# A change to a kernel

A Trainium2 kernel in Tile. Each change is traced through the code before it is run; then its result is given, and at the end why.

## The inputs

From the reference program:

~~~python
D_MODEL = 1024
BATCH = 1
SEQ = 1024
DEPTH = 1
DEC_BATCH = 8
DEC_SEQ = 8
PAST_LEN = 512
PAGE_SIZE = 128
N_BRANCH = 4
MIX_W = D_MODEL // 4
SB_HEADS = 4
SB_HD = MIX_W // SB_HEADS
SB_BLOCK = 128
SB_BIAS_INIT = -7.0
CONV_W = 3
RW_HD = 64
RW_HEADS = MIX_W // RW_HD
RW_DECAY_LORA = 32
RW_A_LORA = 32
RW_G_LORA = 64
RW_COLS = 3 * MIX_W + RW_DECAY_LORA + RW_A_LORA + RW_G_LORA
RW_GN_EPS = 64e-5
CHUNK = 128
SGU_GROUPS = 4
SGU_GD = MIX_W // SGU_GROUPS
N_MEM = 256
X_HEADS = 4
X_HD = D_MODEL // X_HEADS
D_FF = 4 * D_MODEL
ALPHA = (2 * DEPTH) ** 0.25
BETA = (8 * DEPTH) ** -0.25
LN_EPS = 1e-5
OFF_B = 3 * MIX_W
OFF_C = 6 * MIX_W
OFF_D = OFF_C + RW_COLS
IN_COLS = OFF_D + 2 * MIX_W
kernel_name = 'stickbreak_conv_rwkv7_sgu_hybrid_step'
~~~

The reference program's inputs, by name, type and shape:

~~~text
x_prompt: float32 [1, 1024, 1024]
x_sample: float32 [8, 8, 1024]
mem_prompt: float32 [1, 256, 1024]
cache_k: float32 [1, 40, 128, 4, 64]
cache_v: float32 [1, 40, 128, 4, 64]
page_table: int32 [8, 4]
cache_mem_k: float32 [1, 8, 256, 4, 256]
cache_mem_v: float32 [1, 8, 256, 4, 256]
state_conv: float32 [1, 8, 2, 256]
state_wkv: float32 [1, 8, 4, 64, 64]
state_shift: float32 [1, 8, 896]
w_in: float32 [1, 1024, 2944]
sb_bias: float32 [1, 4]
w_gate: float32 [1, 1024, 4096]
b_gate: float32 [1, 4096]
w_branch: float32 [1, 4, 256, 1024]
w_o: float32 [1, 1024, 1024]
conv_w: float32 [1, 3, 256]
rw_mu: float32 [1, 896]
rw_w0: float32 [1, 256]
rw_w2: float32 [1, 32, 256]
rw_a0: float32 [1, 256]
rw_a2: float32 [1, 32, 256]
rw_g2: float32 [1, 64, 256]
rw_kk: float32 [1, 256]
rw_ka: float32 [1, 256]
rw_rk: float32 [1, 4, 64]
rw_gn_g: float32 [1, 256]
rw_gn_b: float32 [1, 256]
sgu_ln_g: float32 [1, 256]
sgu_ln_b: float32 [1, 256]
sgu_ws: float32 [1, 4, 128, 128]
sgu_b: float32 [1, 4, 128]
w_mq: float32 [1, 1024, 1024]
w_mk: float32 [1, 1024, 1024]
w_mv: float32 [1, 1024, 1024]
w_mo: float32 [1, 1024, 1024]
w_up: float32 [1, 1024, 4096]
w_down: float32 [1, 4096, 1024]
ln1_g: float32 [1, 1024]
ln1_b: float32 [1, 1024]
ln2_g: float32 [1, 1024]
ln2_b: float32 [1, 1024]
ln3_g: float32 [1, 1024]
ln3_b: float32 [1, 1024]
~~~

## The kernel

This version passes the check below. Parts that the changes do not touch are left out, as marked.

~~~python
from contextlib import ExitStack
import numpy as np
import concourse.bass as bass
import concourse.tile as tile
from concourse import mybir
F32 = mybir.dt.float32
F32R = mybir.dt.float32r
I32 = mybir.dt.int32
AF = mybir.ActivationFunctionType
ALU = mybir.AluOpType
AX = mybir.AxisListType
PSUM = bass.MemoryType.PSUM
DRAM = bass.MemoryType.DRAM
T = 1088
NP = 1024
CH = ((0, 384), (384, 384), (768, 320))
DEC = float(np.exp(-0.5))
ALPHA = float(2.0 ** 0.25)
C_BG, C_CONV, C_MU, C_W0, C_A0, C_KK, C_KA, C_RK, C_GNG, C_GNB, C_SB = 0, 32, 38, 45, 47, 49, 51, 53, 55, 57, 59
NVEC = 63
CTEMPS = 7
ABUFS = 4
EARLY, LATE = (1, 3), (2, 0)
HR = (slice(0, 64), slice(64, 128))
# ... lines 25 to 30 stand in the diff
        self.ctx, self.tc, self.nc, self.I, self.O, self.dbg = ctx, tc, tc.nc, I, O, dbg
        self.wk2 = False
    def pool(self, name, bufs=1, **kw):
        if kw.get("space") is not DRAM:
            kw["reuse_waits"] = "tile"
        return self.tc.tile_pool(name=name, bufs=bufs, **kw)
    def g(self, name, shape=None, pool=None, dtype=F32):
        return (pool or self.gp).tile(shape or [128, 1152], dtype, name=name, tag="g")
    def mm_ps(self, name="mm"):
        self.mmi += 1
        return self.mmp[self.mmi % len(self.mmp)].tile([128, 512], F32, name=name, tag="mm")
    def wk_ps(self, name="wk", tag="wk"):
        return self.psw.tile([128, 512], F32, name=name, tag=tag, bufs=2 if tag == "wk" and self.wk2 else None)
    def act_tables(self, *after):
        ld = self.nc.scalar.preload_act_table_set("natural_log_exp_and_others")
        for a in after:
            self.tc.add_manual_dep(ld.ins, a.ins.name, mybir.DependencyInfo(mybir.DependencyClass.NoSync, mybir.DependencyReason.DATA),
                                   reason="the functions before it are in another set")
    def split_w(self, src, eng=None, pool=None):
        nc = self.nc
        if pool:
            ph, pl = pool
        else:
            self.wi += 1
            ph, pl = self.wp[self.wi % len(self.wp)]
        raw = self.wraw.tile([128, 1024], F32, name="wraw", tag="raw")
        nc.sync.dma_start(raw, src)
        hi = ph.tile([128, 1024], F32R, name="whi", tag="hi")
        lo = pl.tile([128, 1024], F32R, name="wlo", tag="lo")
        nc.scalar.copy(hi, raw)
        (eng or self.lo_eng).tensor_sub(lo, raw, hi.bitcast(F32))
        return hi, lo
    def gemm_b(self, ps, n, w, x, kts=8, first=True, last=True):
        nc = self.nc
        steps = []
        for kt in range(kts):
            (wh, wl), (xh, xl) = w(kt), x(kt)
            steps += [(wh, xh), (wh, xl), (wl, xh)]
        for i, (a, b) in enumerate(steps):
            nc.tensor.matmul(ps[:, :n], a, b, start=first and i == 0, stop=last and i == len(steps) - 1)
    def gemm_a(self, ps, n, t, act, w, kts=8):
        nc = self.nc
        steps = []
        for kt in range(kts):
            ah, al = act(kt, t)
            wh, wl = w(kt)
            steps += [(ah, wh), (ah, wl)] if t == 8 else [(ah, wh), (al, wh), (ah, wl)]
        for i, (a, b) in enumerate(steps):
            nc.tensor.matmul(ps[:, :n], a, b, start=i == 0, stop=i == len(steps) - 1)
    @staticmethod
    def chunk_act(hi, lo):
        def f(kt, t):
            c, o = (2, 256) if t == 8 else (t // 3, (t % 3) * 128)
            return hi[c][:, kt, o:o + 128], (None if t == 8 else lo[c][:, kt, o:o + 128])
        return f
    def split_act(self, ps, hi, lo, c, kt, off, n):
        nc = self.nc
        nc.scalar.copy(hi[c][:, kt, off:off + n], ps)
        nc.vector.tensor_sub(lo[c][:, kt, off:off + n], ps, hi[c][:, kt, off:off + n].bitcast(F32))
        e = off + n
        if c == 2 and e == 320:
            nc.vector.tensor_copy(hi[2][:, kt, 320:384], lo[2][:, kt, 256:320].bitcast(F32))
    def run(self):
        tc, nc, I, O = self.tc, self.nc, self.I, self.O
# ... lines 95 to 103 left out
        vec = self.vec = const.tile([128, NVEC], F32, name="vec")
        eps = self.eps = const.tile([128, 4], F32, name="eps")
        self.ap = ctx.enter_context(self.pool("act", side="right"))
        self.xhi, self.xlo = self.new_act()
        self.xact = self.chunk_act(self.xhi, self.xlo)
        nc.sync.dma_start(vec, I["vec"])
        nc.sync.dma_start(ident, I["ident"])
        nc.vector.memset(eps[:, 0:1], 1e-5)
        nc.vector.memset(eps[:, 1:2], 64e-5)
        nc.vector.memset(eps[:, 2:3], 1.0)
        self.hC = self.dr.tile([128, 7, 1097], F32, name="hC")
        self.hD = self.dr.tile([128, 9, 512], F32, name="hD")
        self.qk = self.dr.tile([4, 128, T], F32, name="qk")
        self.vA = self.dr.tile([2, 128, 1152], F32, name="vA")
        self.br = [self.dr.tile([2, 128, T], F32, name=f"br{i}") for i in range(4)]
        self.early = {i: self.dr.tile([8, 128, T], F32, name=f"gate{i}") for i in EARLY}
        self.mkv = self.dr.tile([2, 128, 2048], F32, name="mkv")
        self.bonus = self.dr.tile([128, 2, T], F32, name="bonus")
# ... lines 122 to 145 left out
        self.fill(None)
# ... lines 147 to 150 left out
        self.xp = s_m.enter_context(self.pool("mixs", 8))
        self.pw = s_m.enter_context(self.pool("pw"))
        self.sp = s_m.enter_context(self.pool("prod"))
        self.mp = s_m.enter_context(self.pool("brp", 8))
# ... lines 155 to 160 left out
        self.rest(act, w)
    def fill(self, step):
        for _ in range(UNITS[step] if step else 1000):
            if next(self.units, None) is None:
                break
    def fillers(self):
        groups = self.groups()
        load, run = next(groups)
        w = load()
        while run:
            units = run(w)
            yield next(units)
            load, run_next = next(groups, (None, None))
            w = load and load()
            for u in units:
                yield u
            run = run_next
        next(groups, None)
    def groups(self):
        yield from self.h_d()
# ... lines 181 to 192 stand in the diff
                    if m:
                        yield m
            yield None, None
    def load_x(self, c):
        nc, I = self.nc, self.I
        n = CH[c][1]
        for k in range(8):
            rv = self.ct("xraw").rearrange("p r n -> p (r n)")[:, :n]
            nc.sync.dma_start(rv, I[f"x{c}"][:, k, :])
            nc.scalar.copy(self.xhi[c][:, k, :n], rv)
            nc.vector.tensor_sub(self.xlo[c][:, k, :n], rv, self.xhi[c][:, k, :n].bitcast(F32))
        if c == 2:
            nc.vector.tensor_copy(self.xhi[2][:, :, 320:384], self.xlo[2][:, :, 256:320].bitcast(F32))
    def h_tile(self, src, chunks=(0, 1, 2), w=None):
        hi, lo = w or self.split_w(src)
        for c in chunks:
            c0, n = CH[c]
            ps = self.mm_ps()
            self.gemm_b(ps, n, lambda kt: (hi[:, kt * 128:kt * 128 + 128], lo[:, kt * 128:kt * 128 + 128]),
                        lambda kt: (self.xhi[c][:, kt, :n], self.xlo[c][:, kt, :n]))
            yield c, c0, n, ps
    def h_a(self):
        nc, I, O = self.nc, self.I, self.O
        def tile(m):
            def run(w):
                st = self.g("stA", pool=self.db)
                for c, c0, n, ps in self.h_tile(None, w=w):
                    nc.scalar.copy(st[:, c0:c0 + n], ps[:, :n])
                    if c < 2:
                        yield 1
                nc.gpsimd.dma_start(self.qk[m], st[:, :T])
                if m >= 2:
                    nc.gpsimd.dma_start(O["kT"][m - 2], st[:, :T])
                yield 1
            return lambda: self.split_w(I["w_in"][7 + m]), run
        def values(w):
            wv = lambda kt: tuple(a[:, (kt % 4) * 256:(kt % 4) * 256 + 256] for a in w[kt // 4])
            st = [self.g("stv", [128, 9, 128], self.db) for _ in range(2)]
            for t in range(9):
                ps = self.mm_ps()
                self.gemm_a(ps, 256, t, self.xact, wv)
                for pr in range(2):
                    p = ps[:, pr * 128:pr * 128 + 128]
                    if t < 8:
                        nc.scalar.copy(st[pr][:, t, :], p)
                    else:
                        nc.vector.memset(st[pr][64:128, 8, :], 0.0)
                        nc.scalar.copy(st[pr][0:64, 8, :], p[64:128])
# ... lines 241 to 249 left out
        yield lambda: [self.split_w(I["w_v"][j]) for j in range(2)], values
    def sb_chunk(self, ps, w, bias, carry, mask):
        nc = self.nc
        z, e = (self.ab.tile([128, 512], F32, name=x, tag=x) for x in ("z", "e"))
        nc.scalar.activation(z[:, :w], ps, AF.Identity, scale=0.125, bias=bias)
# ... lines 255 to 258 left out
        nc.scalar.activation(e[:, :w], e[:, :w], AF.Exp)
        nc.scalar.activation(e[:, :w], e[:, :w], AF.Ln, bias=self.eps[:, 2:3])
# ... lines 261 to 264 left out
        nc.vector.tensor_tensor_scan(rev, rev, rev, carry if carry is not None else 0.0, op0=ALU.add, op1=ALU.max)
        nc.vector.tensor_sub(z[:, :w], z[:, :w], e[:, :w])
        nc.scalar.activation(z[:, :w], z[:, :w], AF.Exp)
        return z, e
    def branch_a(self, ca):
        nc, I = self.nc, self.I
# ... lines 271 to 276 left out
        nc.vector.tensor_scalar(ptf[:, 0:32], ptf[:, 0:32], 128.0, am[:, 512:513], op0=ALU.mult, op1=ALU.add)
        nc.vector.tensor_scalar(ptf[:, 32:40], ptf[:, 32:40], 32.0, am[:, 513:514], op0=ALU.mult, op1=ALU.add)
# ... lines 279 to 281 left out
        for pr in range(2):
            qs = ca.tile([128, 64], F32, name="qs", tag="qs", bufs=2)
            nc.sync.dma_start(qs, self.qk[pr][:, NP:T])
# ... lines 285 to 290 left out
            nc.sync.dma_start(kv[:, 0:64], self.qk[2 + pr][:, NP:T])
# ... lines 292 to 295 left out
            own.append((qb, kv, qc.rearrange("p s r -> p (s r)")))
        bias = ca.tile([128, 1], F32, name="sbb")
        nc.vector.tensor_mul(bias, self.vec[:, C_SB:C_SB + 1], am[:, 514:515])
        for h in range(1, 4):
            nc.vector.scalar_tensor_tensor(bias, self.vec[:, C_SB + h:C_SB + h + 1], am[:, 514 + h:515 + h], bias, op0=ALU.mult, op1=ALU.add)
        wP = ca.tile([128, 4, 8, 2, 16], F32, name="wP")
        nc.gpsimd.memset(wP, 0.0)
        K, V, Q = {}, {}, {}
        def raw(src, n):
            t = self.ab.tile([128, 512], F32, name="zr", tag="z")[:, :2 * n].rearrange("p (h n) -> p h n", n=n)
            for r in HR:
                nc.sync.dma_start(t[r], src.rearrange("(h e) n -> e h n", h=2))
            return t
        def keys(pr, ob):
            for q in range(2):
                c0 = 512 * ob + 256 * q
                t = raw(self.qk[2 + pr][:, c0:c0 + 256], 256)
                if q == 0:
                    K[pr, ob] = [self.gp.tile([128, 512], F32R, name="k2", tag="k2", bufs=6) for _ in range(2)]
                h = self.ab.tile([128, 2, 256], F32R, name="kh", tag="wT", bufs=3)
                nc.scalar.copy(h, t)
                for hh in range(2):
                    k = K[pr, ob][hh][:, 256 * q:256 * q + 256]
                    nc.scalar.copy(k[0:64], t[0:64, hh])
# ... lines 320 to 322 left out
        def queries(pr, i):
            t = raw(self.qk[pr][:, 128 * i:128 * i + 128], 128)
            hi, lo = Q[pr, i] = [self.gp.tile([128, 2, 128], F32R, name=f"q{x}", tag=f"q{x}", bufs=2) for x in "hl"]
            nc.scalar.copy(hi, t)
            nc.vector.tensor_sub(lo, t, hi.bitcast(F32))
        keys(0, 0)
        queries(0, 0)
        for pr in range(2):
            smp = self.sample_a(pr, own, bias, am, rows, wP)
            alone = False
            for i in range(8):
                if i < 7 or pr == 0:
                    queries(*((pr, i + 1) if i < 7 else (1, 0)))
                if i == 2:
                    keys(pr, 1)
                if i == 6 and pr == 0:
                    keys(1, 0)
                if i % 4 == 0:
                    yT = self.ab.tile([128, 512], F32, name="yT", tag="yT", bufs=1)
                n = (i + 1) * 128
                yps = self.wk_ps("yps", "y")
                carry = [None, None]
                for ob in range(i // 4, -1, -1):
                    o = 512 * ob
                    w = min(512, n - o)
                    zps = [self.psw.tile([128, 512], F32, name="z", tag="z", bufs=1) for _ in range(2)]
                    for hh in range(2):
                        for x in range(2):
                            nc.tensor.matmul(zps[hh][:, :w], Q[pr, i][x][:, hh, :], K[pr, ob][hh][:, :w], start=x == 0, stop=x == 1)
                    for hh in range(2):
                        wt, S = self.sb_chunk(zps[hh][:, :w], w, self.vec[:, C_SB + 2 * pr + hh:C_SB + 2 * pr + hh + 1], carry[hh],
# ... lines 354 to 359 stand in the diff
                        ps = self.transpose_sb([wt[:, j * 128:j * 128 + 128] for j in range(w // 128)])
                        nc.scalar.copy(wT[:, :w // 128, :], ps[:, :w].rearrange("p (j q) -> p j q", q=128))
                        self.fill("wt")
                        for j in range(w // 128):
                            nc.tensor.matmul(yps[HR[hh], 0:128], V[pr, ob][:, j, HR[hh]], wT[:, j, :], start=first and j == 0, stop=ob == 0 and j == w // 128 - 1)
                nc.vector.tensor_copy(yT[:, i % 4 * 128:i % 4 * 128 + 128], yps[:, 0:128])
                if i % 4 == 3:
                    nc.gpsimd.dma_start(self.br[0][pr, :, i * 128 - 384:i * 128 + 128], yT)
            for _ in smp:
                self.fill("z")
    def transpose_sb(self, blocks):
        ps = self.psw.tile([128, 512], F32, name="wtp", tag="wtp", bufs=1)
        for j, b in enumerate(blocks):
            self.nc.tensor.transpose(ps[:b.shape[-1], j * 128:j * 128 + 128], b, self.ident)
        return ps
    def gather(self, t, src, rows, j):
        self.nc.gpsimd.indirect_dma_start(t, None, src, bass.IndirectOffsetOnAxis(ap=rows[:, j:j + 1], axis=0))
    def sample_a(self, s4, own, bias, am, rows, wP):
        nc, I = self.nc, self.I
        zp = self.psw.tile([128, 512], F32, name="zp", tag="d", bufs=1)
# ... lines 380 to 386 left out
        for p in range(2):
            for j in range(4):
# ... lines 389 to 391 left out
                ahead.append((p, j, kp))
# ... lines 393 to 399 left out
        for pr in range(2):
            nc.tensor.matmul(zo[64 * pr:64 * pr + 64, 0:64], own[pr][2][:, 64 * s4:64 * s4 + 64], own[pr][1][:, 0:64], start=True, stop=True)
        m0 = 256 + 128 * s4
        wo, S = self.sb_chunk(zo[:, 0:64], 64, bias, None, (0, 64, am[:, m0:m0 + 64], am[:, m0 + 64:m0 + 128]))
        wp, _ = self.sb_chunk(zp, 512, bias, S[:, 0:1], None)
        yield False
        ps = self.transpose_sb([wp[:, u::4] for u in range(4)])
        src = ps.rearrange("p (a s r) -> p a s r", s=2, r=16)
        dst = wP.rearrange("p u a s r -> p (u a) s r").rearrange("p (c t) s r -> p c (t s) r", t=2)
        for par in range(2):
            nc.vector.tensor_copy(dst[:, :, 3 * par, :], src[:, :, par, :])
# ... lines 411 to 413 left out
        for pr in range(2):
# ... lines 415 to 426 left out
        ps = self.transpose_sb([ys])
        yo = self.ab.tile([128, 64], F32, name="yos", tag="yos", bufs=2)
        for hh in range(2):
            nc.vector.tensor_copy(sv(yo[HR[hh]], 8), ps[HR[hh], 0:128].rearrange("p (s h q) -> p s h q", h=2, q=8)[:, :, hh, :])
        nc.gpsimd.dma_start(self.br[0][:, :, NP + 32 * s4:NP + 32 * s4 + 32].rearrange("r p n -> p r n"), yo.rearrange("p (r n) -> p r n", r=2))
    def branch_b(self):
        nc, I, O, db = self.nc, self.I, self.O, self.db
        load = lambda j: lambda: self.split_w(I["w_in"][11 + j])
        for pr in range(2):
            col = lambda j, pr=pr: self.vec[:, C_CONV + 2 * j + pr:C_CONV + 2 * j + pr + 1]
            x = {}
            def c_part(w, x=x):
                gc = x["gc"] = self.g("gc", pool=db)
                for c, c0, n, ps in self.h_tile(None, w=w):
                    nc.scalar.copy(gc[:, c0:c0 + n], ps[:, :n])
                    yield 1
            def h_part(w, x=x, pr=pr, col=col):
# ... lines 444 to 449 left out
                for c, c0, n, ps in self.h_tile(None, w=w):
                    m = min(n, NP - c0)
                    nc.vector.tensor_mul(zp[:, 2 + c0:2 + c0 + m], gc[:, c0:c0 + m], ps[:, :m])
                    if m < n:
                        nc.vector.tensor_mul(smp[:, :, 2:10], gc[:, NP:T].rearrange("p (s x) -> p s x", x=8),
# ... lines 455 to 462 left out
                nc.vector.tensor_scalar(y[:, :1104], zp[:, 0:1104], col(0), None, op0=ALU.mult)
                for j in (1, 2):
                    nc.vector.scalar_tensor_tensor(y[:, :1104], zp[:, j:j + 1104], col(j), y[:, :1104], op0=ALU.mult, op1=ALU.add)
                yield 1
            def b_part(w, x=x, pr=pr):
                gc, y = x["gc"], x["y"]
                for c, c0, n, ps in self.h_tile(None, w=w):
                    m = min(n, NP - c0)
                    nc.vector.tensor_mul(gc[:, c0:c0 + m], y[:, c0:c0 + m], ps[:, :m])
                    if m < n:
                        nc.vector.tensor_mul(gc[:, NP:T].rearrange("p (s x) -> p s x", x=8),
# ... lines 474 to 477 left out
                nc.gpsimd.dma_start(self.br[1][pr], gc[:, :T])
# ... lines 479 to 482 left out
    def h_d(self):
        nc, I = self.nc, self.I
        for half in range(2):
            def run(w, half=half):
                wd = lambda kt: tuple(a[:, (kt % 4) * 256:(kt % 4) * 256 + 256] for a in w[kt // 4])
                for t0 in (0, 4, 8):
                    st = self.g("stD", [128, 4, 256], self.db)
                    nt = min(4, 9 - t0)
                    P = 128 if t0 < 8 else 64
                    for t in range(t0, t0 + nt):
                        ps = self.mm_ps()
                        self.gemm_a(ps, 256, t, self.xact, wd)
                        d = st[:, t - t0, :]
                        if t < 8:
                            nc.scalar.copy(d, ps[:, :256])
                        else:
                            nc.scalar.copy(d[0:64], ps[64:128, :256])
                            nc.vector.tensor_add(d[0:64], d[0:64], ps[0:64, :256])
                        if t < t0 + nt - 1:
                            yield 1
                    nc.gpsimd.dma_start(self.hD[:P, t0:t0 + nt, half * 256:half * 256 + 256], st[:P, :nt])
                    yield 1
            yield lambda half=half: [self.split_w(I["w_d"][half * 2 + j]) for j in range(2)], run
    def branch_d(self, dp):
        nc, I, O = self.nc, self.I, self.O
# ... lines 508 to 519 left out
        for t0, nt in ((0, 4), (4, 4), (8, 1)):
# ... lines 521 to 523 left out
            for hf, d in enumerate((u, v)):
                nc.sync.dma_start(d[:P, :nt], self.hD[:P, t0:t0 + nt, hf * 256:hf * 256 + 256])
                last.append(nc.scalar.activation(d[:P, :nt], d[:P, :nt], AF.Gelu_apprx_tanh))
# ... lines 527 to 533 left out
            nc.vector.tensor_scalar(rs[:P, :nt, 0:1], mv[:P, :nt, 1:2], 1e-5, None, op0=ALU.add)
            self.rsqrt(rs[:P, :nt, 0:1], rs[:P, :nt, 1:2], rs[:P, :nt, 2:3])
            for t in range(nt):
                nc.vector.tensor_scalar(v[:P, t, :], v[:P, t, :], mv[:P, t, 0:1], rs[:P, t, 2:3], op0=ALU.subtract, op1=ALU.mult)
            for i, f in enumerate((nc.vector.tensor_mul, nc.vector.tensor_add)):
# ... lines 539 to 541 left out
            self.fill("d0")
            for g in range(4):
                e = slice(64 * g, 64 * g + 64)
# ... lines 545 to 547 left out
                nc.vector.scalar_tensor_tensor(u[:P, :nt, e], pv, sb[:P, b0 + g:b0 + g + 1], u[:P, :nt, e], op0=ALU.add, op1=ALU.mult)
            self.fill("d1")
            for pr in range(2):
# ... lines 551 to 555 left out
                nc.scalar.copy(yT[:, :n], ps[:, :n])
                nc.gpsimd.dma_start(self.br[3][pr, :, t0 * 128:t0 * 128 + n], yT[:, :n])
    def layer_norm(self, d, P, n, g, b):
        nc = self.nc
        ng = (n + 511) // 512
        st = self.sm.tile([128, 2, 6], F32, name="bn", tag="bn")
# ... lines 562 to 567 left out
        nc.vector.tensor_scalar(rs[:P, 0:1], mv[:P, 1:2], 1e-5, None, op0=ALU.add)
        self.rsqrt(rs[:P, 0:1], rs[:P, 1:2], rs[:P, 2:3])
        nc.vector.tensor_scalar(d, d, mv[:P, 0:1], rs[:P, 2:3], op0=ALU.subtract, op1=ALU.mult)
# ... lines 571 to 576 left out
    def h_c(self, cc):
        nc, I, O = self.nc, self.I, self.O
# ... lines 579 to 581 left out
        st, w = {}, {}
# ... lines 583 to 586 left out
        def part(m, chunks):
            smp = sv(st[m][:, 1025:1097], 9)
            for c, c0, n, ps in self.h_tile(None, chunks, w[m]):
                k = min(n, NP - c0)
                nc.scalar.copy(st[m][:, 1 + c0:1 + c0 + k], ps[:, :k])
                if k < n:
                    nc.scalar.copy(smp[:, :, 1:9], sv(ps[:, k:n], 8))
# ... lines 594 to 613 left out
    def branch_c(self, cc):
        nc, I, O = self.nc, self.I, self.O
        vec = self.vec
# ... lines 617 to 634 left out
        nxt = self.c_pre(order[1])
        self.fill("first")
        for i, c in enumerate(order):
# ... lines 638 to 648 left out
            d, nxt = nxt, after
        for hh in range(2):
            nc.gpsimd.dma_start(O["p_wkv"][HR[hh]], self.S[0][HR[hh], :, hh, :])
    def c_pre(self, c):
        nc, vec, cc = self.nc, self.vec, self.cc
# ... lines 654 to 660 left out
        def shifted(m, k, name, tag="t"):
            raw, xs = self.ct("raw"), self.cf(name, n, tag)
# ... lines 663 to 681 left out
        sg, a = self.cf("sg", n), self.cf("aa", n)
        for rows, dst, b in ((slice(0, 32), sg, C_W0), (slice(32, 64), a, C_A0)):
            ps = self.wk_ps("lo")
# ... lines 685 to 691 left out
        for pr in range(2):
# ... lines 693 to 710 left out
        nc.scalar.activation(Pp, Pp, AF.Exp, scale=-DEC)
        Pi = sg
        kk, rn = self.cf("kkv", n), self.cf("rn", n)
        for pr in range(2):
            nc.scalar.mul(kk[:, pr], k[:, pr], V(C_KK, pr))
        nc.scalar.activation(rn, kk, AF.Square)
        ps = headsum(rn)
        nc.vector.tensor_scalar(rn, ps, 1e-24, None, op0=ALU.max)
        self.rsqrt(rn, self.cf("rs", n), kk)
        at, bh, kh, v = (self.cf(q, n, "v") for q in ("at", "bh", "kh", "v"))
# ... lines 721 to 724 left out
        for pr in range(2):
# ... lines 726 to 730 left out
        for pr in range(2):
            nc.vector.scalar_tensor_tensor(r[:, pr], r[:, pr], V(C_RK, pr), k[:, pr], op0=ALU.mult, op1=ALU.mult)
        raw = self.ct("raw")
# ... lines 734 to 742 left out
        ps = headsum(r)
        nc.vector.tensor_mul(r, ps, v)
        c0 = NP if smp else 256 * c
# ... lines 746 to 752 left out
        nc.scalar.activation(r, r, AF.Exp, scale=-0.5)
# ... lines 754 to 758 left out
    def c_blocks(self, d):
# ... lines 760 to 762 left out
        at, bh, kh, rt, v = (d[q] for q in ("at", "bh", "kh", "rt", "v"))
# ... lines 764 to 771 left out
        self.fill("blk")
        for pr in range(2):
            for b in range(nblk):
                pb, cs = 2 * pr + b, slice(128 * b, 128 * b + nb)
                ps = self.wk_ps("tk")
                for i, s in enumerate((at, bh, kh, v)):
                    nc.tensor.transpose(ps[:nb, i * 128:i * 128 + 128], s[:, pr, cs], self.ident)
                nc.scalar.copy(tok[:nb, pb].rearrange("p k f -> p (k f)"), ps[:nb, 128:512])
                nc.scalar.copy(X[:nb, pb, :, 1, :], ps[:nb, 0:128].rearrange("p (h i) -> p h i", h=2))
                lm = cc.tile([128, 2, 2, 128], F32, name="lm", tag="lm", bufs=2)
                for hh in range(2):
                    g = self.psw.tile([128, 4, 128], F32, name="gr", tag="gr", bufs=2)
                    for j, (p, q) in enumerate(((bh, at), (bh, rt), (kh, at), (kh, rt))):
                        nc.tensor.matmul(g[:nb, j, :nb], p[HR[hh], pr, cs], q[HR[hh], pr, cs], start=True, stop=True)
                    nc.vector.tensor_mul(LM[:nb, pb, hh, :, :nb], g[:nb, 0:2, :nb], lte)
                    nc.vector.tensor_mul(lm[:nb, hh, :, :nb], g[:nb, 2:4, :nb], lte)
                xy = self.wk_ps("xy")
# ... lines 789 to 793 left out
                nc.scalar.copy(X[:nb, pb, :, 0, :], xy[:nb, 0:128].rearrange("p (h i) -> p h i", h=2))
                nc.scalar.copy(Y[:, pr, cs], xy[:, 128:128 + nb])
    def c_solve(self, d):
# ... lines 797 to 810 left out
        for t in range(1, 32):
# ... lines 812 to 814 left out
            nc.vector.tensor_reduce(Ti[:, 0:h, t:t + 1], tv, axis=AX.X, op=ALU.add)
# ... lines 816 to 820 left out
    def c_uw(self, d):
# ... lines 822 to 827 left out
        if not smp:
            p1 = []
            for pr in range(2):
                p1.append(self.wk_ps("u1"))
                for i in range(4):
                    nc.tensor.matmul(p1[pr][:, i * 128:i * 128 + 128], TT[:, 4 * pr + i, :], Xf[:, (4 * pr + i) * 128:(4 * pr + i) * 128 + 128], start=True, stop=True)
            self.fill("u1")
            for pr in range(2):
                e1 = self.ct("e1").rearrange("p r n -> p (r n)")[:, 0:512].rearrange("p (h f) -> p h f", f=128)
                nc.scalar.copy(e1.rearrange("p h f -> p (h f)"), p1[pr])
# ... lines 838 to 842 left out
            self.fill("u2")
        for pr in range(2):
            ps = self.wk_ps("uw")
# ... lines 846 to 851 left out
            nc.scalar.copy(X[:nb, 2 * pr:2 * pr + nblk, :, 0, :], ps[:nb, 0:128 * nblk].rearrange("p (b h i) -> p b h i", h=2, i=64))
            nc.scalar.copy(WT[:, pr, 0:nb * nblk], ps[:, 256:256 + nb * nblk])
        self.fill("uw")
    def c_chain(self, d):
        nc, cc = self.nc, self.cc
        cols = lambda pr: slice(64 * pr, 64 * pr + 64)
        wide = lambda pr: slice(128 * pr, 128 * pr + 128)
# ... lines 859 to 862 left out
        for hh in range(2):
            nc.vector.tensor_mul(S2[HR[hh], :, hh, :], S[HR[hh], :, hh, :], pc[HR[hh], :, 4:5].to_broadcast([64, 2, 64]))
        S, S2 = S2, S
        for kx in range(4):
            b, q, ts = kx // 2, HR[kx % 2], slice(64 * kx, 64 * kx + 64)
            SA = cc.tile([128, 2, 2, 64], F32, name="SA", tag="SA", bufs=2)
            st = self.psa.tile([128, 2, 512], F32, name="st", tag="st")
# ... lines 870 to 880 left out
            self.fill("chain2")
            for pr in range(2):
                nc.tensor.matmul(sn[:, wide(pr)], tok[q, 2 * pr + b, 0], flat(SA[q, pr]), start=False, stop=pr == 1)
            for pr in range(2):
                for hh in range(2):
                    nc.vector.scalar_tensor_tensor(S2[HR[hh], pr, hh, :], sn[HR[hh], 128 * pr + 64 * hh:128 * pr + 64 * hh + 64], pc[HR[hh], pr, kx:kx + 1],
                                                   tmp[HR[hh], pr, :], op0=ALU.mult, op1=ALU.add)
# ... lines 888 to 891 left out
            self.fill("chain")
            S, S2 = S2, S
        self.S = [S, S2]
    def c_sample(self, d):
        nc, I, O, cm, cc = self.nc, self.I, self.O, self.cm, self.cc
        tok, Mrb, X, WT, rt, Y, pc = (d[q] for q in ("tok", "Mrb", "X", "WT", "rt", "Y", "pc"))
        for pr in range(2):
# ... lines 899 to 904 left out
            yps, ym = self.wk_ps("yss"), self.wk_ps("ym")
# ... lines 906 to 908 left out
            for hh in range(2):
# ... lines 910 to 914 left out
                self.fill("smp")
                nc.tensor.matmul(ym[R, 0:64], SA[0:64, R], Mrb[0:64, 2 * pr, hh, 0:64], start=True, stop=True)
                for i, (src, lh) in enumerate(((SA[0:64, R], tok[0:64, 2 * pr, 0, R]), (tok[0:64, 2 * pr, 2, R], tok[0:64, 2 * pr, 1, R]))):
                    ex = self.ct("ex").rearrange("p r n -> p (r n)")[0:64, 0:512]
                    nc.vector.tensor_mul(ex.rearrange("p (s e) -> p s e", e=64), src[:, None, :].to_broadcast([64, 8, 64]),
# ... lines 920 to 926 left out
    def c_norm(self, d):
        nc, vec, cc, n = self.nc, self.vec, self.cc, d["n"]
        V = lambda q, pr: vec[:, q + pr:q + pr + 1]
        c0 = NP if d["c"] == 4 else 256 * d["c"]
# ... lines 931 to 933 left out
        nc.sync.dma_start(bo, self.bonus[:, :, c0:c0 + n])
        ps = self.wk_ps("gn")
        pv = ps[:, :2 * n].rearrange("p (r n) -> p r n", n=n)
        nc.tensor.matmul(pv, self.bones, Y, start=True, stop=True)
        nc.vector.scalar_tensor_tensor(Y, pv, -1.0 / 64, Y, op0=ALU.mult, op1=ALU.add)
        nc.scalar.activation(q, Y, AF.Square)
        self.fill("norm")
        ps = self.wk_ps("gn")
        pv = ps[:, :2 * n].rearrange("p (r n) -> p r n", n=n)
        nc.tensor.matmul(pv, self.bones, q, start=True, stop=True)
        nc.vector.tensor_scalar(q, pv, 1.0 / 64, 64e-5, op0=ALU.mult, op1=ALU.add)
        self.rsqrt(q, q2, Y)
        for pr in range(2):
            nc.scalar.activation(Y[:, pr], Y[:, pr], AF.Identity, scale=V(C_GNG, pr), bias=V(C_GNB, pr))
        nc.vector.tensor_add(Y, Y, bo)
        self.fill("norm")
        ps = self.wk_ps("gt")
        for pr in range(2):
            nc.tensor.matmul(ps[:, pr * n:pr * n + n], self.lw[64:128, 128 * pr:128 * pr + 128], d["tl"][64:128, :n], start=True, stop=True)
        nc.vector.tensor_mul(Y, Y, ps[:, :2 * n].rearrange("p (r n) -> p r n", n=n))
        nc.gpsimd.dma_start(self.br[2][:, :, c0:c0 + n].rearrange("r p n -> p r n"), Y)
    def mem_kv(self, mp):
        nc, I, O = self.nc, self.I, self.O
        mh, ml = [], []
        def memory():
            for j in range(2):
                raw = self.wraw.tile([128, 1024], F32, name="mraw", tag="raw")
                nc.sync.dma_start(raw, I["memT"][j])
                h = mp.tile([128, 4, 256], F32R, name=f"memh{j}")
                l = mp.tile([128, 4, 256], F32R, name=f"meml{j}")
                rv = raw.rearrange("p (k n) -> p k n", n=256)
                nc.scalar.copy(h, rv)
                nc.vector.tensor_sub(l, rv, h.bitcast(F32))
                mh.append(h)
                ml.append(l)
        x = lambda kt: (mh[kt // 4][:, kt % 4, :], ml[kt // 4][:, kt % 4, :])
        def run(m):
            def units(w):
                if m == 0:
                    memory()
                ps = self.mm_ps()
                self.gemm_b(ps, 256, lambda kt: tuple(a[:, kt * 128:kt * 128 + 128] for a in w), x)
                st = mp.tile([128, 256], F32, name="mst", tag="mst", bufs=2)
                nc.scalar.copy(st, ps[:, :256])
                if m < 8:
                    for o in (self.mkv[0][:, m * 256:m * 256 + 256], O["mkT"][:, m, :]):
                        nc.sync.dma_start(o, st)
                    yield 1
                    return
                yield 1
                tp = self.mm_ps("mtr")
                for t in range(2):
                    nc.tensor.transpose(tp[:, t * 128:t * 128 + 128], st[:, t * 128:t * 128 + 128], self.ident)
                st = mp.tile([128, 256], F32, name="mst", tag="mst", bufs=2)
                nc.scalar.copy(st, tp[:, :256])
                sw = st.rearrange("p (t n) -> p t n", t=2)
                c = slice((m - 8) * 128, (m - 8) * 128 + 128)
                for o in (self.mkv[1].rearrange("p (t n) -> p t n", t=2)[:, :, c], O["mv"][:, :, c]):
                    nc.sync.dma_start(o, sw)
                yield 1
            return units
        for m in range(16):
            yield lambda m=m: self.split_w(I["w_mkv"][m]), run(m)
    def load_br(self, pool, i):
        nc = self.nc
        bh, bl = ([self.g(x, [128, T], pool, F32R) for _ in range(2)] for x in ("bhi", "blo"))
        for c, (c0, n) in enumerate(CH):
            raw = self.wraw.tile([128, 1024], F32, name="braw", tag="raw")
            rv = raw[:, :2 * n].rearrange("p (k n) -> p k n", n=n)
            nc.sync.dma_start(rv, self.br[i][:, :, c0:c0 + n].rearrange("k p n -> p k n"))
            for k in range(2):
# ... lines 1005 to 1081 stand in the diff
        last = [add(LATE[1], m) for m in (6, 7)]
        act = None
        for c in range(3):
            for a in last:
                next(a)
            act = act or self.new_act()
            if c == 2:
                self.wp, self.wi = [w3, w3, *self.wp], -1
                w = [self.split_w(I["w_o"][0, j]) for j in range(4)]
            self.split_mix(mix, act, c)
        return act, w
    def new_act(self):
        hi = [self.ap.tile([128, 8, 384], F32R, name=f"ah{c}") for c in range(3)]
        lo = [self.ap.tile([128, 8, 384 if c < 2 else 320], F32R, name=f"al{c}") for c in range(3)]
        return hi, lo
    def split_mix(self, mix, act, c):
        nc = self.nc
        hi, lo = act
        c0, n = CH[c]
        for m in range(8):
            src = mix[m][:, c0:c0 + n]
            nc.scalar.copy(hi[c][:, m, :n], src)
            nc.vector.tensor_sub(lo[c][:, m, :n], src, hi[c][:, m, :n].bitcast(F32))
            if c == 2:
                nc.vector.tensor_copy(hi[2][:, m, 320:384], lo[2][:, m, 256:320].bitcast(F32))
    def out_proj(self, act, wsrc, xsrc, lnw, spill=None, w0=None):
# ... lines 1108 to 1111 left out
        y, new = [], None
        for half in range(2):
            w = w0 if w0 and half == 0 else [self.split_w(wsrc[half, j]) for j in range(4)]
            ws = lambda kt: tuple(a[:, (kt % 2) * 512:(kt % 2) * 512 + 512] for a in w[kt // 2])
            hs = slice(half * 512, half * 512 + 512)
            for t in range(9):
                P = 128 if t < 8 else 64
                if half == 0:
                    yt = self.g("yacc", [128, 1024])
                    nc.sync.dma_start(yt[:P], xsrc(t))
                    y.append(yt)
                ps = self.mm_ps()
                self.gemm_a(ps, 512, t, self.chunk_act(*act), ws)
                nc.vector.scalar_tensor_tensor(y[t][:P, hs], y[t][:P, hs], ALPHA, ps[:P], op0=ALU.mult, op1=ALU.add)
                if t == 8:
                    ex = self.exp.tile([64, 512], F32, name="ex8", tag="ex8", bufs=1)
                    nc.scalar.copy(ex, ps[64:128])
                    nc.vector.tensor_add(y[t][:P, hs], y[t][:P, hs], ex)
                if half == 1:
# ... lines 1131 to 1133 left out
                    if t >= 3:
                        new = new or self.new_act()
                        self.to_act(new, y, t - 3)
        for t in (6, 7, 8):
            self.to_act(new, y, t)
        return y, new
    def norm_rows(self, d, P, g, b):
        nc = self.nc
        st = self.sm.tile([128, 2, 6], F32, name="bn", tag="bn")
# ... lines 1143 to 1147 left out
        nc.scalar.activation(rs[:P, 0:1], mv[:P, 1:2], AF.Sqrt, bias=self.eps[:P, 0:1])
        nc.vector.reciprocal(rs[:P, 0:1], rs[:P, 0:1])
        nc.vector.scalar_tensor_tensor(rs[:P, 1:2], mv[:P, 0:1], -1.0, rs[:P, 0:1], op0=ALU.mult, op1=ALU.mult)
        for i in range(2):
            c = slice(i * 512, i * 512 + 512)
            nc.scalar.activation(d[:, c], d[:, c], AF.Identity, scale=rs[:P, 0:1], bias=rs[:P, 1:2])
            nc.vector.tensor_mul(d[:, c], d[:, c], g[:, c])
            nc.gpsimd.tensor_add(d[:, c], d[:, c], b[:, c])
    def to_act(self, act, y, t):
        nc = self.nc
        hi, lo = act
        P = 128 if t < 8 else 64
        c, o = (2, 256) if t == 8 else (t // 3, (t % 3) * 128)
        for j in range(2):
            ps = self.wk_ps("tr")
# ... lines 1163 to 1166 left out
            ks = slice(4 * j, 4 * j + 4)
            nc.scalar.copy(hi[c][:, ks, o:o + P], pv)
            nc.vector.tensor_sub(lo[c][:, ks, o:o + P], pv, hi[c][:, ks, o:o + P].bitcast(F32))
            if t == 8:
                nc.vector.tensor_copy(hi[2][:, ks, 320:384], lo[2][:, ks, 256:320].bitcast(F32))
    def softmax(self, ps, name="pT"):
# ... lines 1173 to 1176 left out
        nc.vector.tensor_scalar(mx, mx, -0.0625, None, op0=ALU.mult)
        p = sm.tile([128, 2, 256], F32, name="p", tag="p", bufs=2)
        su = sm.tile([128, 2], F32, name="su", tag="su", bufs=2)
        for h in range(2):
            nc.scalar.activation(p[:, h, :], v[:, h, :], AF.Exp, bias=mx[:, h:h + 1], scale=0.0625, accum_out=su[:, h:h + 1])
        nc.vector.reciprocal(su, su)
        for h in range(2):
            nc.vector.tensor_scalar(p[:, h, :], p[:, h, :], su[:, h:h + 1], None, op0=ALU.mult)
        tp = self.wk_ps("ptr")
# ... lines 1186 to 1189 left out
        nc.scalar.copy(pT.rearrange("p a b -> p (a b)"), tp)
        return pT
    def sample_x(self, qs, split):
        nc, I, pm = self.nc, self.I, self.pm
# ... lines 1194 to 1196 left out
        def own(src, name):
# ... lines 1198 to 1200 left out
            for s4 in range(4):
                v, c = src(s4), 8 * s4
                nc.scalar.copy(t4[:, :, :, s4, c:c + 8], v)
# ... lines 1204 to 1206 left out
        for s2, hp in parts:
            qz = own(lambda s4: qs[:, 4 * hp:4 * hp + 4, 32 * s2 + 8 * s4:32 * s2 + 8 * s4 + 8].rearrange("p (a b) q -> p a b q", b=2), "qz")
            ps = self.wk_ps("sps")
            for s4 in range(4):
                w = self.split_w(I["cmk"][4 * s2 + s4, hp])
# ... lines 1212 to 1217 left out
            r, lo = slice(64 * s2 + 32 * hp, 64 * s2 + 32 * hp + 32), pm.tile([128, 512], F32, name="slo", tag="p", bufs=2)
            nc.scalar.copy(lo[r], ps[32:64])
            nc.vector.tensor_add(z[r], lo[r], ps[0:32])
        pT = self.softmax(z, "pTs").rearrange("p (h k) (s a t) -> p k h s a t", k=2, s=2, a=2)
        for s2, hp in parts:
            pz = own(lambda s4: pT[:, :, :, s2, hp, 8 * s4:8 * s4 + 8], "pz")
            ps = self.wk_ps("ops")
            for s4 in range(4):
                w = self.split_w(I["cmv"][4 * s2 + s4, hp])
# ... lines 1227 to 1233 left out
            nc.scalar.copy(o[0:64], ps[0:64])
            tr = self.wk_ps("otr")[:, 0:128].rearrange("p (k t) -> p k t", t=32)
            for k in range(4):
                nc.tensor.matmul(tr[:, k, :], o[0:64, k * 128:k * 128 + 128], sel, start=True, stop=True)
            split(tr, 32, 2, 256 + 32 * s2, slice(4 * hp, 4 * hp + 4))
    def rest(self, act, w):
        nc, I, O, ctx = self.nc, self.I, self.O, self.ctx
# ... lines 1241 to 1244 left out
        rows = lambda d: (lambda t: d[t * 128:min(T, t * 128 + 128)])
# ... lines 1246 to 1251 left out
        q = [self.g("q") for _ in range(8)]
        at = self.new_act()
        qs = pm.tile([128, 8, 64], F32, name="qs")
        for m in range(8):
            hi, lo = self.split_w(I["w_mq"][m])
            for c, (c0, n) in enumerate(CH):
                ps = self.mm_ps()
                self.gemm_b(ps, n, lambda kt: (hi[:, kt * 128:kt * 128 + 128], lo[:, kt * 128:kt * 128 + 128]),
                            lambda kt: (x1[0][c][:, kt, :n], x1[1][c][:, kt, :n]))
                k = min(n, NP - c0)
                nc.scalar.copy(q[m][:, c0:c0 + k], ps[:, :k])
                if k < n:
                    nc.scalar.copy(qs[:, m, :], ps[:, k:n])
        def split(ps, n, c, o, ks):
            nc.scalar.copy(at[0][c][:, ks, o:o + n], ps)
            nc.vector.tensor_sub(at[1][c][:, ks, o:o + n], ps, at[0][c][:, ks, o:o + n].bitcast(F32))
        sample = self.sample_x(qs, split)
        for t in range(8):
            c, o = t // 3, (t % 3) * 128
            for hp in range(2):
                ps = self.mm_ps("sc")
# ... lines 1273 to 1278 left out
                ov = self.wk_ps("ov")
# ... lines 1280 to 1285 left out
                split(ov.rearrange("p (k q) -> p k q", q=128), 128, c, o, slice(4 * hp, 4 * hp + 4))
            for _ in range(4):
                next(sample)
        for _ in sample:
            pass
# ... lines 1291 to 1295 left out
        def up(m, pool):
            h_, l_ = self.g("fh", pool=fp, dtype=F32R), self.g("fl", pool=pool, dtype=F32R)
            hi, lo = self.split_w(I["w_up"][m])
            for c, (c0, n) in enumerate(CH):
                ps = self.mm_ps()
                self.gemm_b(ps, n, lambda kt: (hi[:, kt * 128:kt * 128 + 128], lo[:, kt * 128:kt * 128 + 128]),
                            lambda kt: (x2[0][c][:, kt, :n], x2[1][c][:, kt, :n]))
# ... lines 1303 to 1305 left out
                nc.scalar.copy(h_[:, c0:c0 + n], r[:, :n])
                nc.vector.tensor_sub(l_[:, c0:c0 + n], r[:, :n], h_[:, c0:c0 + n].bitcast(F32))
            nc.vector.tensor_copy(h_[:, T:1152], l_[:, NP:T].bitcast(F32))
            return h_, l_
        def down(ms, hl, last=None):
            w = [self.split_w(I["w_down"][m]) for m in ms]
            act = lambda kt, t: tuple(a[:, t * 128:t * 128 + 128] for a in hl[kt])
            for t in (range(9) if not last else (8, *range(8))):
                P = 128 if t < 8 else 64
                for half in range(2):
                    hs = slice(half * 512, half * 512 + 512)
# ... lines 1317 to 1376 left out
    for c, (c0, n) in enumerate(CH):
# ... lines 1378 to 1386 left out
    d["w_gate"] = _ktiles(a["w_gate"][0], 128).reshape(32, 128, 1024)
# ... lines 1388 to 1427 left out
def _post(o):
# ... lines 1429 to 1434 left out
    pw = o["p_wkv"].reshape(2, 64, 2, 64).transpose(2, 0, 3, 1).reshape(1, 1, 4, 64, 64)
# ... lines 1436 to 1444 left out
    return tuple(np.ascontiguousarray(x) for x in out)
# ... lines 1446 to 1459 left out
~~~

## The check

Each version is built for the chip and then run in the instruction-level simulator with its race detector on. The run must end, and the outputs must be finite and agree with the reference within bounds. A version can fail by a data race, a semaphore race, a deadlock, NaN or inf, wrong values, a read of memory that it has not written, or a refusal by the build. The simulator fills memory that was never written with NaN and refuses most reads of bytes that still belong to an earlier tile. Tile gives a tile its slot at its first write; tiles of one tag take their slots in the order in which the code first writes them, while other ready work may be reordered; a deadlock over slots is found when the kernel is built.

## Change 1, to the kernel above

~~~diff
--- before.py
+++ after.py
@@ -25,6 +25,7 @@
 def sv(a, x):
     return a.rearrange("p (s x) -> p s x", x=x)
 AHEAD = 1
+MORE = ()
 UNITS = dict(first=8, pre=1, blk=1, u1=1, u2=0, uw=0, chain=1, chain2=0, smp=1, norm=1, d0=1, d1=1, z=1, wt=0)
 class Kern:
     def __init__(self, ctx, tc, I, O, dbg=None):
@@ -181,12 +182,9 @@
         yield from self.h_a()
         yield from self.branch_b()
         mem = self.mem_kv(self.memx)
-        yield next(mem)
         self.s_db.close()
         with self.pool("early", 4) as ep:
-            self.pw = ep
             for i in EARLY:
-                yield next(mem)
                 for g in self.gate_early(ep, i):
                     yield g
                     m = next(mem, None)
@@ -354,6 +352,8 @@
                                               (i * 128 - o, 128, am[:, 0:128], am[:, 128:256]) if carry[hh] is None else None)
                         first, carry[hh] = carry[hh] is None, S[:, 0:1]
                         self.fill("z")
+                        if hh and (pr, i) in MORE:
+                            self.fill("z")
                         if not alone or ob == 0 and hh == 1:
                             alone = next(smp, False)
                         wT = self.ab.tile([128, 4, 128], F32, name="wT", tag="wT", bufs=3)
@@ -1005,77 +1005,74 @@
                 nc.scalar.copy(bh[k][:, c0:c0 + n], rv[:, k, :])
                 nc.vector.tensor_sub(bl[k][:, c0:c0 + n], rv[:, k, :], bh[k][:, c0:c0 + n].bitcast(F32))
         return bh, bl
-    def gate_w(self, i, m):
-        nc, I = self.nc, self.I
-        w = self.split_w(I["w_gate"][8 * i + m])
+    def branch_w(self, i, m):
+        nc = self.nc
         raw = self.wraw.tile([128, 1024], F32, name="pwr", tag="raw")[:, :256]
-        nc.sync.dma_start(raw, I["w_br"][i, m])
+        nc.sync.dma_start(raw, self.I["w_br"][i, m])
         ph = self.pw.tile([128, 256], F32R, name="pwh", tag="pwh", bufs=2)
         pl = self.pw.tile([128, 256], F32R, name="pwl", tag="pwl", bufs=2)
         nc.scalar.copy(ph, raw)
         nc.vector.tensor_sub(pl, raw, ph.bitcast(F32))
-        return w, (ph, pl)
-    def gate_tile(self, i, m, br, pp_ps, sgp, early=False, w=None):
-        nc, I = self.nc, self.I
-        bh, bl = br
-        (hi, lo), (ph, pl) = w or self.gate_w(i, m)
-        for c, (c0, n) in enumerate(CH):
-            cs = slice(c0, c0 + n)
-            ps = self.mm_ps()
-            self.gemm_b(ps, n, lambda kt: (hi[:, kt * 128:kt * 128 + 128], lo[:, kt * 128:kt * 128 + 128]),
-                        lambda kt: (self.xhi[c][:, kt, :n], self.xlo[c][:, kt, :n]))
-            pp = pp_ps()
-            self.gemm_b(pp, n, lambda kt: (ph[:, kt * 128:kt * 128 + 128], pl[:, kt * 128:kt * 128 + 128]),
-                        lambda kt: (bh[kt][:, cs], bl[kt][:, cs]), kts=2)
-            sg = sgp.tile([128, 384], F32, name="sg", tag="sg", bufs=2 if early else 3)
-            b = 8 * i + m
-            if early:
-                r, d = sg[:, :n], sgp.tile([128, 384], F32, name="sd", tag="sd", bufs=2)[:, :n]
-                nc.vector.tensor_scalar(d, ps[:, :n], self.vec[:, b:b + 1], -80.0, op0=ALU.add, op1=ALU.max)
-                nc.scalar.activation(d, d, AF.Exp, scale=-1.0)
-                nc.scalar.activation(r, d, AF.Ln, bias=self.eps[:, 2:3])
-                nc.scalar.activation(r, r, AF.Exp, scale=-1.0)
-                nc.vector.scalar_tensor_tensor(d, d, 1.0, r, op0=ALU.add, op1=ALU.mult)
-                nc.vector.scalar_tensor_tensor(r, d, 2.0, r, op0=ALU.subtract, op1=ALU.mult)
-                nc.vector.scalar_tensor_tensor(r, r, -1.0, pp[:, :n], op0=ALU.mult, op1=ALU.mult)
-                yield cs, r
-                continue
-            nc.scalar.activation(sg[:, :n], ps[:, :n], AF.Sigmoid, bias=self.vec[:, b:b + 1])
-            nc.vector.tensor_mul(sg[:, :n], sg[:, :n], pp[:, :n])
-            yield cs, sg[:, :n]
+        return ph, pl
     def gate_early(self, pool, i):
-        br = []
         def run(m):
             def units(w):
-                if m == 0:
-                    br.extend(self.load_br(pool, i))
-                for cs, p in self.gate_tile(i, m, br, lambda: self.mm_ps("pp"), pool, True, w):
-                    self.nc.sync.dma_start(self.early[i][m, :, cs], p)
+                for c, c0, n, ps in self.h_tile(None, w=w):
+                    st = pool.tile([128, 384], F32, name="gst", tag="gst", bufs=3)
+                    self.nc.scalar.copy(st[:, :n], ps[:, :n])
+                    self.nc.sync.dma_start(self.early[i][m, :, c0:c0 + n], st[:, :n])
                     yield 1
             return units
         for m in range(8):
-            yield lambda m=m: self.gate_w(i, m), run(m)
+            yield lambda m=m: self.split_w(self.I["w_gate"][8 * i + m]), run(m)
     def gates(self, w3):
-        nc, I, mp = self.nc, self.I, self.mp
-        w = self.gate_w(LATE[0], 0)
-        br = self.load_br(mp, LATE[0])
-        mix = []
+        nc, I = self.nc, self.I
+        w0 = self.split_w(I["w_gate"][8 * LATE[0]])
+        br, mix, begun = {}, {}, set()
+        for i in (LATE[0], EARLY[0]):
+            br[i] = self.load_br(self.mp, i)
         def add(i, m):
-            if i == LATE[0]:
-                mix.append(self.g("mix", pool=self.xp))
-                nc.sync.dma_start(mix[m][:, :T], self.early[EARLY[0]][m])
-                ad = self.sp.tile([128, T], F32, name="add", tag="add", bufs=2)
-                nc.sync.dma_start(ad, self.early[EARLY[1]][m])
-                nc.gpsimd.tensor_add(mix[m][:, :T], mix[m][:, :T], ad)
-            for cs, p in self.gate_tile(i, m, br, lambda: self.wk_ps("pp"), self.sp, w=None if i != LATE[0] or m else w):
-                nc.gpsimd.tensor_add(mix[m][:, cs], mix[m][:, cs], p)
+            early = i in EARLY
+            if early:
+                gm = self.sp.tile([128, T], F32, name="add", tag="add", bufs=2)
+                nc.sync.dma_start(gm, self.early[i][m])
+            else:
+                w = w0 if i == LATE[0] and m == 0 else self.split_w(I["w_gate"][8 * i + m])
+            p = self.branch_w(i, m)
+            bh, bl = br[i]
+            if m not in mix:
+                mix[m] = self.g("mix", [128, T], self.xp)
+            part = lambda a, kt: tuple(x[:, kt * 128:kt * 128 + 128] for x in a)
+            for c, (c0, n) in enumerate(CH):
+                cs = slice(c0, c0 + n)
+                if early:
+                    src = sg = gm[:, cs]
+                else:
+                    ps = self.mm_ps()
+                    self.gemm_b(ps, n, lambda kt: part(w, kt), lambda kt: (self.xhi[c][:, kt, :n], self.xlo[c][:, kt, :n]))
+                    src, sg = ps[:, :n], self.sp.tile([128, 384], F32, name="sg", tag="sg", bufs=3)[:, :n]
+                pp = self.wk_ps("pp")
+                self.gemm_b(pp, n, lambda kt: part(p, kt), lambda kt: (bh[kt][:, cs], bl[kt][:, cs]), kts=2)
+                nc.scalar.activation(sg, src, AF.Sigmoid, bias=self.vec[:, 8 * i + m:8 * i + m + 1])
+                first = (m, c) not in begun
+                begun.add((m, c))
+                nc.vector.tensor_mul(mix[m][:, cs] if first else sg, sg, pp[:, :n])
+                if not first:
+                    nc.gpsimd.tensor_add(mix[m][:, cs], mix[m][:, cs], sg)
                 yield
+        def early(i):
+            for m in range(8):
+                yield from add(i, m)
         for m in range(8):
-            if m == 4:
-                nxt = self.load_br(mp, LATE[1])
+            if m % 4 == 0:
+                i = EARLY[m // 4]
+                if m:
+                    br[i] = self.load_br(self.mp, i)
+                more = early(i)
             for _ in add(LATE[0], m):
-                pass
-        br = nxt
+                for _ in range(3):
+                    next(more, None)
+        br[LATE[1]] = self.load_br(self.mp, LATE[1])
         for m in range(6):
             for _ in add(LATE[1], m):
                 pass
~~~

### Trace

1. The hunks, in order.
 - `MORE = ()` is a new constant.
 - `groups()` loses three things: `yield next(mem)` before `self.s_db.close()`, `self.pw = ep`, and `yield next(mem)` per early branch.
 - `branch_a` gains a fill under `(pr, i) in MORE`.
 - `gate_w` becomes `branch_w`, with tags "raw", "pwh" and "pwl".
 - `gate_tile` goes. `gate_early` now stores raw gate products through tag "gst" (3 slots of 1536 bytes) into `self.early[i][m]`.
 - `gates` loads these products (tag "add", 2 slots), applies the sigmoid, and interleaves an early branch with `LATE[0]`. It touches "mix", "sg", the `brp` pool (8 slots) and PSUM "mm" and "wk".

2. `MORE` is empty, so `(pr, i) in MORE` is never true. The attention loop keeps its old fill count.

3. Do all 16 memory groups still come out? Two branches times eight gate groups call `next(mem, None)` 16 times, and `mem_kv` yields `for m in range(16)`. The last pull gives m=15, so nothing is lost. `yield None, None` is inside the `with`, so "early" stays open until `next(groups, None)`, after the last units.

4. When does `s_db.close()` run relative to the last group that uses `self.db`? `fillers` does `yield next(units)`, then `next(groups, ...)`, then `load()`, and only then `for u in units`. The group generator is therefore advanced after the first unit of the current group.
 - Before: while the last `branch_b` group was current, the advance stopped at `yield next(mem)`. The rest of that group ran. The close came on the next advance, with memory group 0 current.
 - After: the same advance leaves `branch_b`, executes `self.s_db.close()`, opens `early`, and returns the first gate group. The remaining units of the last `branch_b` group come afterwards.

5. What do those units touch? Lines 479 to 482, which yield the groups of `branch_b`, are left out. `h_part` reads the `gc` of `c_part`, and `b_part` reads `x["gc"], x["y"]`, so `b_part` has to be last. `gc` is made by `self.g("gc", pool=db)`, in the pool that `s_db` appears to hold. In `b_part` the statement `nc.vector.tensor_mul(gc[:, c0:c0 + m], y[:, c0:c0 + m], ps[:, :m])` runs for c0 = 0, 384 and 768, and `nc.gpsimd.dma_start(self.br[1][pr], gc[:, :T])` follows. Its yields are among the unprinted lines 474 to 477 and 479 to 482. With a yield per chunk, as in `c_part`, the first unit is c=0. Then c=1, c=2 and the store for pr=1 are issued with the pool already closed. If the only yield is the one after the store, nothing is left over. The fillers' granularity makes a yield per chunk the likelier form.

6. Could late accesses be harmless? In code order the leftovers still precede the first write of "gst", because the intervening `load()` is `split_w`, which uses other pools. No new `db` tile is seen to be allocated in the printed part of `b_part`. If releases are collected from all accessors after tracing, "gst" would wait for the store and the numbers would be right. If the pool's tiles are released at the close, `gc` and `y` are used after their release. The Tile page gives each tile a release that depends on all its accessors, but it does not say whether an access after the pool's close is refused. This stays the open fault.

7. `self.pw`: `branch_w` is called only from `add` in `gates`. `self.pw = s_m.enter_context(self.pool("pw"))` stands among the mixing pools. The call of `gates` is in left-out lines, but the pools `xp`, `sp` and `mp` that it uses are opened beside `pw`. No early reader of `self.pw` remains.

8. `brp` slots: each `load_br` makes four "g" tiles. Branches 2 and 1 fill eight. In m=0..3 there are 4·3·3 = 36 `next(more)` calls against 8·3 = 24 yields, so branch 1 is finished before branch 3 is loaded at m=4. Branch 2 is still live, and four slots are free. In m=4..7 branch 3 finishes likewise, so branch 0 finds eight free. Slots are taken as they become free, not in fixed rotation, which closes this.

9. "pwh" and "pwl" have two slots. Late m=0 holds one; early m=0 holds the second through its three chunks. Early m=1 begins after those, so one late and one early are live. The third `next` stops at c=2, after its matmuls were emitted. For m=6 and 7 of `LATE[1]` exactly two are live. "add" holds at most one unfinished gate tile. The early path calls no `split_w`, so weight slots see the late sequence only.

10. Values in `gates`: at m=0, c=0 the late branch is first, and `begun` sends the product to `mix[0][:, 0:384]`. Early m=0, c=0 then multiplies in `sg` and adds. Early m=1, c=0 runs before late m=1 and writes `mix[1]` first. Every (m, c) gets one write and three adds: four branches. Bias column `8 * i + m` is the old one.

11. Engine rules: the multiply takes `sg` from SBUF and `pp` from PSUM, one PSUM input. The skill's PSUM page says GpSimd cannot access PSUM; the GpSimd add takes `mix` and `sg`, both SBUF. `early` inside `add` is a local flag and does not disturb the outer function. `mix` at 1088 columns covers `split_mix`, whose last slice is 768:1088. `gst[:, :n]` is written before its store for n = 384, 384 and 320.

12. Weighing: the gate rewrite holds in slots, bytes and sums. What remains is step 4, the removed spacer that kept `s_db` open until `b_part` ended. With a yield per chunk the late use is certain on every schedule, and, if such a use is refused, it shows while the kernel is being built, as a use of a tile whose pool is released. Passing depends on the unprinted yields or on releases that follow late accessors. The forecast leans narrowly to a refusal by the build.

Verdict before the run: the build refuses it (chance of passing: 46 in 100).

### Result

The version passed the check.

## Why change 1 passed

A near version read memory that it had not written, or went out of bounds:

~~~text
RuntimeError: Attempt to read data for sbuf tensor mix_8854 (id: 868) accessed memory that's potentially conflicting with
  - cmask_858 (line 618, 
~~~

From that version to this one:

~~~diff
--- before.py
+++ after.py
@@ -1029,5 +1029,5 @@
         nc, I = self.nc, self.I
         w0 = self.split_w(I["w_gate"][8 * LATE[0]])
-        br, mix = {}, {}
+        br, mix, begun = {}, {}, set()
         for i in (LATE[0], EARLY[0]):
             br[i] = self.load_br(self.mp, i)
@@ -1041,6 +1041,5 @@
             p = self.branch_w(i, m)
             bh, bl = br[i]
-            new = m not in mix
-            if new:
+            if m not in mix:
                 mix[m] = self.g("mix", [128, T], self.xp)
             part = lambda a, kt: tuple(x[:, kt * 128:kt * 128 + 128] for x in a)
@@ -1056,6 +1055,8 @@
                 self.gemm_b(pp, n, lambda kt: part(p, kt), lambda kt: (bh[kt][:, cs], bl[kt][:, cs]), kts=2)
                 nc.scalar.activation(sg, src, AF.Sigmoid, bias=self.vec[:, 8 * i + m:8 * i + m + 1])
-                nc.vector.tensor_mul(mix[m][:, cs] if new else sg, sg, pp[:, :n])
-                if not new:
+                first = (m, c) not in begun
+                begun.add((m, c))
+                nc.vector.tensor_mul(mix[m][:, cs] if first else sg, sg, pp[:, :n])
+                if not first:
                     nc.gpsimd.tensor_add(mix[m][:, cs], mix[m][:, cs], sg)
                 yield
~~~

The easiest place to break is which branch writes a slice of `mix` first, now that `add(LATE[0], m)` and `more` interleave. Late m=0 yields after c=0. The three `next(more, None)` calls then run early m=0 through c=0, 1 and 2, although late has written only `mix[0][:, 0:384]`.

The near version took `new = m not in mix` once per `add` call. Early m=0 found `mix[0]` already allocated, so for c=1 and c=2 it took the path `nc.gpsimd.tensor_add(mix[m][:, cs], mix[m][:, cs], sg)` on columns 384:768 and 768:1088, which nothing had written. The message fits: a read of `mix_8854` meets bytes that still belong to `cmask_858`. It does not name the slice, so early m=0, c=1 is the likely one. Late c=1 and c=2 would afterwards have overwritten the early products.

`first = (m, c) not in begun` decides per slice. Early m=0 writes c=1 and c=2, and late adds to them. Early m=1 to m=7 write all their slices before late reaches them, so each slice gets one write and three adds. The rule comes from the code and the message: a tile that exists is not a tile whose slice is written.

On a chip. No chip run of this version is shown, and a pass in the simulator leaves that open.

The trace in hindsight. Step 4 found a real reordering: `self.s_db.close()` now runs after the first unit of the last `branch_b` group, not after the first unit of memory group 0. Step 6 left open whether a late access to `gc` would be refused; step 12 made it the leading fault, calling the late use certain for a yield per chunk and leaning narrowly to a refusal. No printed line showed such a refusal, nor that `b_part` had units left. The printed order held the counterweight that step 6 itself noted: such accesses would still be traced before the first write of "gst". The passing run shows no refusal, race or wrong value there; whether `b_part` had no units left or its late accesses were harmless is not settled. The passing version therefore does not have the fault of step 4 in any form that the check sees.

Step 10 reached the right guard and the right sum, but traced only c=0 of m=0 and early m=1. It skipped early m=0 at c=1 and c=2, the two slices where allocation and first write part. `for _ in range(3)` inside the loop over `add(LATE[0], m)` shows them.

To carry over. When two generators that accumulate into shared tiles are interleaved, list the first toucher of every slice and check that the choice between write and add is made per slice, not by whether the tile was allocated.
